# A change to a kernel

A Trainium2 kernel in raw Bass. Each change is traced through the code before it is run; then its result is given, and at the end why.

## The inputs

From the reference program:

~~~python
D_MODEL = 1024
BATCH = 1
SEQ = 256
DEPTH = 1
DEC_BATCH = 1
DEC_SEQ = 512
PAST_LEN = 128
DIFF_HEADS = 4
DIFF_HEAD_DIM = 64
DIFF_WIDTH = DIFF_HEADS * 2 * DIFF_HEAD_DIM
NA_HEADS = 8
NA_HEAD_DIM = 64
NA_WIDTH = NA_HEADS * NA_HEAD_DIM
GRID_W = 64
NA_WIN_ROWS = 8
NA_WIN_COLS = 16
NA_QCB = NA_WIN_COLS
NA_KCB = 2 * NA_WIN_COLS
NA_NCB = GRID_W // NA_QCB
GATE_WIDTH = 2 * D_MODEL
IN_SPLITS = [DIFF_WIDTH, 2 * DIFF_WIDTH, 3 * DIFF_WIDTH, 3 * DIFF_WIDTH + NA_WIDTH, 3 * DIFF_WIDTH + 2 * NA_WIDTH, 3 * DIFF_WIDTH + 3 * NA_WIDTH]
IN_WIDTH = 3 * DIFF_WIDTH + 3 * NA_WIDTH + GATE_WIDTH
T5_BUCKETS = 32
T5_MAX_DIST = 128
Q_BLOCK = 128
N_EXPERTS = 16
EXPERT_FF = 2816
CAPACITY_FACTOR = 2
EPS = 1e-6
kernel_name = "hybrid_diffattn_natten_ec_encoder"
_drawn_inputs = setup_inputs
def setup_inputs(seed: int = 0) -> dict:
    key = jax.random.key(seed)
    ks = jax.random.split(key, 24)
    f32 = jnp.float32
    def nrm(k, shape, scale):
        return scale * jax.random.normal(k, shape, f32)
    def gain(k, shape):
        return 1.0 + 0.02 * jax.random.normal(k, shape, f32)
    return {
        "x_prompt": nrm(ks[0], (BATCH, SEQ, D_MODEL), 1.0),
        "x_sample": nrm(ks[1], (DEC_BATCH, DEC_SEQ, D_MODEL), 1.0),
        "norm1_g": gain(ks[2], (DEPTH, D_MODEL)),
        "w_in": nrm(ks[3], (DEPTH, D_MODEL, IN_WIDTH), D_MODEL ** -0.5),
        "diff_q_norm": gain(ks[4], (DEPTH, DIFF_HEAD_DIM)),
        "diff_k_norm": gain(ks[5], (DEPTH, DIFF_HEAD_DIM)),
        "lambda_q1": nrm(ks[6], (DEPTH, DIFF_HEAD_DIM), 0.1),
        "lambda_k1": nrm(ks[7], (DEPTH, DIFF_HEAD_DIM), 0.1),
        "lambda_q2": nrm(ks[8], (DEPTH, DIFF_HEAD_DIM), 0.1),
        "lambda_k2": nrm(ks[9], (DEPTH, DIFF_HEAD_DIM), 0.1),
        "diff_subln_g": gain(ks[10], (DEPTH, 2 * DIFF_HEAD_DIM)),
        "rel_bias": nrm(ks[11], (T5_BUCKETS, DIFF_HEADS), 0.2),
        "na_q_norm": gain(ks[12], (DEPTH, NA_HEAD_DIM)),
        "na_k_norm": gain(ks[13], (DEPTH, NA_HEAD_DIM)),
        "na_rpb": nrm(ks[14], (DEPTH, NA_HEADS, 2 * NA_WIN_ROWS - 1, 2 * NA_WIN_COLS - 1), 0.2),
        "w_branch_diff": nrm(ks[15], (DEPTH, DIFF_WIDTH, D_MODEL), DIFF_WIDTH ** -0.5),
        "w_branch_na": nrm(ks[16], (DEPTH, NA_WIDTH, D_MODEL), NA_WIDTH ** -0.5),
        "w_out": nrm(ks[17], (DEPTH, D_MODEL, D_MODEL), D_MODEL ** -0.5),
        "norm2_g": gain(ks[18], (DEPTH, D_MODEL)),
        "w_router": nrm(ks[19], (DEPTH, D_MODEL, N_EXPERTS), D_MODEL ** -0.5),
        "w_expert_gate": nrm(ks[20], (DEPTH, N_EXPERTS, D_MODEL, EXPERT_FF), D_MODEL ** -0.5),
        "w_expert_up": nrm(ks[21], (DEPTH, N_EXPERTS, D_MODEL, EXPERT_FF), D_MODEL ** -0.5),
        "w_expert_down": nrm(ks[22], (DEPTH, N_EXPERTS, EXPERT_FF, D_MODEL), EXPERT_FF ** -0.5),
    }
def setup_inputs(seed=0):
    import zlib
    import numpy as np
    out = dict(_drawn_inputs(seed))
    spreads = {}
    factors = {'norm1_g': 2.838,
     'diff_q_norm': 4.521,
     'diff_k_norm': 3.909,
     'lambda_q1': 3.732,
     'lambda_k2': 8.0,
     'diff_subln_g': 4.205,
     'na_q_norm': 8.0,
     'na_k_norm': 8.0,
     'na_rpb': 2.69,
     'norm2_g': 3.677}
    for name, (base, spread) in spreads.items():
        noise = np.random.default_rng([zlib.crc32(name.encode()), seed]).standard_normal(out[name].shape)
        drawn = base * np.exp(spread * noise) if base else spread * noise
        out[name] = __import__('jax').numpy.asarray(drawn.astype(out[name].dtype))
    for name, factor in factors.items():
        out[name] = (out[name] * factor).astype(out[name].dtype)
    return out
~~~

## The kernel

This version passes the check below. Parts that the changes do not touch are left out, as marked.

~~~python
import math
from contextlib import ExitStack
import concourse.bass as bass
from concourse import mybir
P = 128
D = 1024
SP_, SS = 256, 512
N = SP_ + SS
NT = N // P
KD = D // P
HW = 512
FF = 2816
E = 16
HF = FF // 2
QF = FF // 4
# ... lines 16 to 20 left out
LAM0 = 0.8 - 0.6 * math.exp(0.0)
# ... lines 22 to 33 left out
AX = mybir.AxisListType
C_ID, C_TOK, C_SLOT, C_POW = 0, 128, 134, 198
C_W = C_POW + 64
R_G1, R_GAIN, R_G2, R_RT = 0, KD, KD + 8, 2 * KD + 8
R_W = R_RT + KD * E
UNIT = 4 * 512
CHUNKS = []
for _stage, _kinds in (("pd", ("q", "k", "v")), ("pn", ("q", "k", "v")),
                       ("g", ("gate_d0", "br_d0", "gate_d1", "br_d1", "gate_n0", "br_n0", "gate_n1", "br_n1")),
                       ("o", ("out0", "out1"))):
    for _kind in _kinds:
        _at = CHUNKS[-1][2] + CHUNKS[-1][3] if CHUNKS else 0
        CHUNKS.append((_stage, _kind, _at, 1 if _kind[:2] == "br" else 2))
# ... lines 47 to 52 stand in the diff
    XU += [("gate", _q, 0), ("gate", _q, 1)]
    if _q == 2:
        XU += [("down", 0, _c) for _c in range(4)]
# ... lines 56 to 62 left out
def after(kind, part, c=1):
# ... lines 64 to 72 left out
def encoder(nc, x_prompt, x_sample, x_turned, w_in, vectors, lambdas, bias_diff, bias_prompt, bias_sample, w_branch_diff, w_branch_na,
            w_out, norm2_g, w_expert_gate, w_expert_up, w_expert_down, consts, y_prompt, y_sample):
    ctx = ExitStack()
    with ctx:
# ... lines 77 to 79 left out
        def sem(name):
            return ctx.enter_context(nc.semaphore(name))
        cst = at("cst", 0, C_W)
        rows = at("rows", 264, R_W)
        small = at("small", 416, 320)
        wrt_v = rows[:, R_RT:R_RT + KD * E].rearrange("p (k e) -> p k e", k=KD)
# ... lines 86 to 93 left out
        hTh = at("hT_high", 7104, 6144, dt=F32R).rearrange("p (k n) -> p k n", k=KD)
        hTl = at("hT_low", 13248, 6144, dt=F32R).rearrange("p (k n) -> p k n", k=KD)
        wraw = at("w_raw", 19392, 2 * UNIT).rearrange("p (b k n) -> p b k n", b=2, k=4)
        wh = at("w_high", 23488, 2 * UNIT, dt=F32R).rearrange("p (b k n) -> p b k n", b=2, k=4)
        wl = at("w_low", 27584, 2 * UNIT, dt=F32R).rearrange("p (b k n) -> p b k n", b=2, k=4)
        qT = at("qT", 31680, 3072).rearrange("p (c n) -> p c n", c=4)
        kT = [at(f"kT{r}", off, 3072).rearrange("p (c n) -> p c n", c=4) for r, off in enumerate((34752, 49280))]
# ... lines 101 to 112 left out
        xT = at("xT", 31680, KD * N).rearrange("p (k n) -> p k n", k=KD)
        junk = at("junk", 37824, 1024)
        lamv = at("lamv", 49024, 256).rearrange("p (v d) -> p v d", v=4)
# ... lines 116 to 142 left out
        xTh = at("xT_high", 25536, KD * CAP, dt=F32R)
        xTl = at("xT_low", 26304, KD * CAP, dt=F32R)
# ... lines 145 to 151 left out
        ident = cst[:, C_ID:C_ID + 128]
        tokid = cst[:, C_TOK:C_TOK + NT]
        slot1 = cst[:, C_SLOT:C_SLOT + 64]
        mhalf = cst[:, C_POW:C_POW + 64]
# ... lines 156 to 164 left out
        lam = small[:, 160:164]
        gains = rows[:, R_GAIN:R_GAIN + 8]
        g1 = rows[:, R_G1:R_G1 + KD]
        g2 = rows[:, R_G2:R_G2 + KD]
# ... lines 169 to 173 left out
        zero = small[0:E, 169:170]
        aff = small[:, 200:296].rearrange("p (t e) -> p t e", t=NT)
        PS = ctx.enter_context(nc.psum_tensor("PS", [P, 8, 512], F32))
# ... lines 177 to 184 stand in the diff
        s_vst = [sem(f"values_stored{half}") for half in range(2)]
        s_vw = [sem(f"value_windows_loaded{i}") for i in range(2)]
        s_pha = sem("act_done_with_stage")
        s_phd = sem("dve_done_with_stage")
        s_dv = sem("dve_chain")
        s_lam = sem("lambda_sums_ready")
        s_lae = sem("lambda_exps_ready")
        w_loaded = [sem(f"unit_loaded{b}") for b in range(2)]
        w_high = sem("unit_high_ready")
        w_split = sem("unit_split_ready")
        w_prod = sem("unit_tile_products")
        x_loaded = [sem(f"x_unit_loaded{b}") for b in range(RAWS)]
        x_high = sem("x_unit_high_ready")
        x_split = sem("x_unit_split_ready")
        x_used = sem("x_unit_used")
        sems = {}
        def S(stage, name):
            k = f"{stage}_{name}"
            if k not in sems:
                sems[k] = sem(k)
            return sems[k]
# ... lines 206 to 221 left out
        def product_done(eng, chunk, t):
            eng.wait_ge(w_prod, NT * (chunk[2] + chunk[3] - 1) + t + 1)
        OUT = UNITS - 4
        def out_done(eng, t, c):
            eng.wait_ge(w_prod, NT * OUT + 2 * OUT_ORDER.index((t, c)) + 2)
        def out_bank(t, c):
            return OUT_ORDER.index((t, c)) % 2
        def second_unit(br):
            return [c[2] for c in CHUNKS if c[0] == {"diff": "pn", "na": "g"}[br]][0] + 1
        def split_slot(n):
            return (wh_o[:, n - OUT - 2], wl_o[:, n - OUT - 2]) if n >= OUT + 2 else (wh[:, n % 2], wl[:, n % 2])
# ... lines 233 to 236 left out
        def _(sp):
            def src_of(stage, kind, u):
                if kind[:2] == "br":
                    return {"d": w_branch_diff, "n": w_branch_na}[kind[3]][int(kind[4])]
                if stage == "o":
                    return w_out[int(kind[3]), u]
                if stage == "g":
                    return w_in[6 + {"d": 0, "n": 2}[kind[5]] + int(kind[6]), u]
# ... lines 245 to 254 stand in the diff
                for u in range(max(u0, 2), u0 + nu):
                    sp.wait_ge(w_split, u - 1)
                    load_unit(u, src_of(stage, kind, u - u0))
                if kind == "gate_d0":
                    grid = v_dram.rearrange("(r c) n -> r c n", c=GW)
                    for half in range(2):
                        for t in range(2 + 2 * half, 4 + 2 * half):
                            sp.wait_ge(S("pn", "pused"), 2 * NT + V_ORDER["pn"].index(t) + 1)
                            sp.dma_start(v_dram[(t - 2) * P:(t - 1) * P, :], vv[:, t, :]
                                         ).then_inc(s_vst[half], 16)
                    for half, j in ((0, 0), (0, 1), (1, 0), (1, 1), (0, 2), (0, 3), (1, 2), (1, 3)):
                        c0 = WINDOWS[j]
# ... lines 267 to 279 stand in the diff
                    b = w % RAWS
                    if kind == "down":
                        f0, nf = DT[c]
                        src = w_expert_down[e, q, :, f0 * D:(f0 + nf) * D]
                        dst = xraw[:, b, 0:nf * D]
                    else:
                        src = (w_expert_gate if kind == "gate" else w_expert_up)[e, q, c]
                        dst = xraw[:, b, 0:4 * QF]
                    sp.dma_start(dst, src).then_inc(x_loaded[b], 16)
        @block.gpsimd
        def _(pool):
# ... lines 291 to 293 left out
                pool.dma_start(bias[:, h % 2, :], bias_diff[h]).then_inc(s_b[h % 2], 16)
            def load_prompt(i):
                pool.dma_start(bias_p[i], bias_prompt[i]).then_inc(S("na", f"bias_prompt{i}"), 16)
# ... lines 297 to 305 stand in the diff
            rsqrt(nrs, nss, NT, S("n1", "ss"), 1, S("n1", "rs"))
            def norm_rs(stage, jobs, w):
                for j in range(jobs):
                    rsqrt(rs[:, j % 4, 0:w], ss[:, j % 4, 0:w], w, S(stage, "ss"), j + 1, S(stage, "rs"))
            norm_rs("pd", 12, 8)
# ... lines 311 to 318 left out
            norm_rs("pn", 12, 8)
# ... lines 320 to 329 left out
            def parts(r, r3, t0, nt):
# ... lines 331 to 336 left out
                for m in range(3):
# ... lines 338 to 340 left out
                    if m < 2:
                        i.then_inc(S("rt", "pool"), 1)
                        pool.wait_ge(S("rt", "pool"), chain[0] + 1)
                        g.tensor_tensor(r, r, part, ALU.subtract).then_inc(S("rt", "pool"), 1)
# ... lines 345 to 354 left out
            for w in range(2):
                n = unit_width(w)
                pool.wait_ge(x_high, w + 1)
                nc.gpsimd.tensor_tensor(xl[:, w, 0:n], xraw[:, w, 0:n], xh[:, w, 0:n].bitcast(F32), ALU.subtract
# ... lines 359 to 366 left out
            def scatter(e):
                pool.wait_ge(S("x", "ye"), e + 2)
                for y, rows, idx in ((y_sample, ye[0:CS, :], idxs), (y_prompt, ye[CS:CAP, :], idxp)):
                    pool.indirect_dma_start(y, bass.IndirectOffsetOnAxis(ap=idx[:, e + 1:e + 2], axis=0), rows, None,
                                            compute_op=ALU.add).then_inc(S("x", "scattered"), 16)
                pool.wait_ge(S("x", "scattered"), 32 * (e + 1))
                pool.sem_inc(S("x", "ye_free"), 1)
            pool.sem_inc(S("x", "ye_free"), 2)
# ... lines 375 to 388 left out
            scatter(E - 1)
            pool.wait_ge(S("x", "xe"), 16 * (E + 1))
        @block.tensor
# ... lines 392 to 398 stand in the diff
                return mm(out, sl, mh, start=False, stop=last)
            def transposes(stage, jt, src, done):
                if jt >= 2:
                    pe.wait_ge(S(stage, "tev"), jt - 1)
                for c in range(4):
                    i = nc.tensor.transpose(PS[:, 6 + jt % 2, c * P:(c + 1) * P], src[:, c * P:(c + 1) * P], ident)
# ... lines 405 to 407 left out
            def chunk_product(chunks, c, u, t, sh, sl, bank_free):
                stage, kind, u0, nu = chunks[c]
                n = u0 + u
                tile = V_ORDER[stage][t] if kind == "v" else t
                if t == 0:
                    pe.wait_ge(w_split, n + 1)
                if u == 0:
                    bank_free(c, t)
                for k in range(4):
                    i = split_product(PS[:, t, :], sh[:, 4 * u + k, tile * P:(tile + 1) * P],
                                      sl[:, 4 * u + k, tile * P:(tile + 1) * P], wh[:, n % 2, k], wl[:, n % 2, k],
                                      u == 0 and k == 0, u == nu - 1 and k == 3)
                i.then_inc(w_prod, 1)
            def after_attention(br, t):
                pe.wait_ge(S(br, "biased" if t < 4 else "aT"), len(ATT[br]))
            def project(stage, before):
                chunks = [c for c in CHUNKS if c[0] == stage]
                steps = chunk_steps(chunks)
                def bank_free(c, t):
                    if c > 0:
# ... lines 428 to 444 stand in the diff
                        transposes(stage, jt, qn[:, jt % 2, :], "tr")
                        jt += 1
            def attend(br, stage, following):
                pe.wait_ge(S(stage, "tev"), 2 * NT)
# ... lines 449 to 452 left out
                for step in range(len(L) + 5):
                    if step < len(L):
# ... lines 455 to 458 left out
                        for m in range(nm):
# ... lines 460 to 462 left out
                            keys = kT[r][half, c, t0 * P:(t0 + nt) * P]
                            if br == "na" and t0 == 2:
                                keys = kT[r][:, c, SP_:N].rearrange("p (r c) -> p r c", c=GW)[
# ... lines 466 to 494 left out
                            i = nc.tensor.transpose(PS[:, 4 + a % 2, c * P:(c + 1) * P],
                                                    maps[:, a % 4, 0, c * P:(c + 1) * P], ident)
                        i.then_inc(S(br, "tr"), 1)
# ... lines 498 to 506 stand in the diff
                if c > 0:
                    kind = chunks[c - 1][1]
                    pe.wait_ge(S("g", "sig" if kind[:4] == "gate" else "mul"), NT * ((c - 1) // 2) + t + 1)
                else:
                    after_attention("na", t)
            def transpose_merged(j):
                t, q = j % NT, j // NT
                if j == 0:
                    pe.wait_ge(S("g", "tev"), 2 * NT)
                    pe.wait_ge(S("g", "mul"), 3 * NT)
                elif j >= NT:
                    pe.wait_ge(S("g", "mul"), 3 * NT + t + 1)
                if j >= 2:
                    pe.wait_ge(S("o", "tev"), j - 1)
# ... lines 521 to 524 left out
            for n, (c, u, t) in enumerate(chunk_steps(chunks)):
# ... lines 526 to 533 left out
                if kind == "gate_n1" and u == 1:
                    transpose_merged(t)
                if kind[:2] == "br" and u == 0 and t == 0:
                    pe.wait_ge(S("g", "tev"), NT if kind[3] == "d" else 2 * NT)
                sh, sl = (yTh, yTl) if kind[:2] == "br" else (hTh, hTl)
                if n >= START_EARLY:
# ... lines 540 to 543 left out
            def out_product(t, c, u, ks=range(4)):
# ... lines 545 to 548 left out
                if t == 0:
                    pe.wait_ge(w_split, OUT + 2 * c + u + 1)
                if c == 0:
                    pe.wait_ge(S("o", "tev"), u * NT + t + 1)
# ... lines 553 to 557 left out
                if ks[-1] == 3:
                    i.then_inc(w_prod, 1)
# ... lines 560 to 562 left out
            def transpose_x(t, halves=(0, 1)):
                for q in halves:
                    pe.wait_ge(S("o", "added"), OUT_ORDER.index((t, q)) + 1)
                    if t > 0:
                        pe.wait_ge(S("n2", "tev"), 2 * (t - 1) + q + 1)
# ... lines 568 to 573 left out
            def router_logits(t, ks=range(KD)):
# ... lines 575 to 577 left out
                for k in ks:
                    if k % 4 == 0:
                        pe.wait_ge(*((S("n2", "tev"), 2 * t + k // 4 + 1) if (t, k) != (NT - 1, 4) else
# ... lines 581 to 584 left out
            def transpose_aff(t):
                pe.wait_ge(S("rt", "aff"), t + 1)
                pe.wait_ge(*((S("rt", "copied"), t - 1) if t >= 2 else (S("o", "tev"), 2 * NT)))
# ... lines 588 to 666 left out
            xT = [a.rearrange("p (k s) -> p k s", k=KD) for a in (xTh, xTl)]
            hT = [a.rearrange("p (f s) -> p f s", f=FT) for a in (hidh, hidl)]
            with pe.Fori(0, E) as e:
                for w, (kind, q, c) in enumerate(XU):
                    b = w % SPLITS
                    pe.wait_ge(x_split, e * NXU + w + 1 + RAWS)
                    if kind == "down":
# ... lines 674 to 677 left out
                        for f in range(nf):
                            g = f0 + f
                            for half in range(2):
                                cols = slice(half * 512, (half + 1) * 512)
                                i = split_product(PS[0:CAP, 4 + half, :], hT[0][:, g, :], hT[1][:, g, :],
                                                  uh[:, f, cols], ul[:, f, cols], q == 0 and g == 0,
                                                  q == 1 and g == FT - 1)
                    else:
# ... lines 686 to 689 left out
                        for k in range(4):
                            for half in range(2):
                                cols = slice(half * QC, (half + 1) * QC)
                                i = split_product(PS[0:CAP, b0 + half, 0:QC], xT[0][:, 4 * c + k, :],
                                                  xT[1][:, 4 * c + k, :], uh[:, k, cols], ul[:, k, cols],
# ... lines 695 to 713 left out
        def _(act):
            a_ = nc.scalar.activation
            unit = [0]
# ... lines 717 to 738 stand in the diff
                    act.wait_ge(S("n1", "sq"), t)
                a_(junk, xv[:, t, :], ACT.Square, accum_out=nss[:, t:t + 1]).then_inc(S("n1", "sq"), 1)
# ... lines 741 to 748 stand in the diff
                a_(sq[:, j % 2, :], src, ACT.Square, scale=scale).then_inc(S(stage, "sq"), 1)
            def evac_t(stage, jt, g0):
                c, t = divmod(jt, NT)
                act.wait_ge(S(stage, "tr"), jt + 1)
                src = PS[:, 6 + jt % 2, :].rearrange("p (c n) -> p c n", c=4)
                gain = gains[:, g0 + c:g0 + c + 1]
                if c == 0 and stage == "pn" and t >= 2:
                    for row in range(2):
                        r = 2 * (t - 2) + row
                        into = qT[:, :, SP_:N].rearrange("p c (j r q) -> p c r j q", j=4, r=8)[:, :, r]
                        i = a_(into, src.rearrange("p c (r j q) -> p c r j q", r=2, j=4)[:, :, row], ACT.Copy,
                               scale=gain)
                elif c == 0:
                    i = a_(qT[:, :, t * P:(t + 1) * P], src, ACT.Copy, scale=gain)
                else:
                    for r in range(2):
                        rows = slice(64 * r, 64 * r + 64)
                        i = a_(kT[r][rows, :, t * P:(t + 1) * P], src[rows], ACT.Copy, scale=gain[rows])
                i.then_inc(S(stage, "tev"), 1)
            def project(stage, g0):
                chunks = [c for c in CHUNKS if c[0] == stage]
                jt = 0
                for c, (_, kind, u0, nu) in enumerate(chunks):
                    split_units(u0 + nu + 1)
                    for t in range(NT):
# ... lines 774 to 777 left out
                        if jt <= j - 2 and jt < 2 * NT:
                            evac_t(stage, jt, g0)
                            jt += 1
# ... lines 781 to 786 stand in the diff
                            square("yd", t, y_tok["diff"][:, t, :])
                    if kind != "v":
                        split_units(u0 + nu + 2)
                act.wait_ge(S(stage, "tev"), 2 * NT)
                act.sem_inc(s_pha, 1)
            def attend(br):
# ... lines 793 to 795 left out
                for step in range(len(L) + 5):
                    a = step
                    if step == len(L) + 1:
                        split_units(second_unit(br) + 1)
                    if a < len(L):
                        n = L[a][3] * P
                        act.wait_ge(S(br, "biased"), a + 1)
                        for m in range(nm):
                            v = maps[:, a % 4, m, 0:n]
                            i = a_(v, v, ACT.Exp, bias=mx[:, a % 4, m:m + 1], scale=-1.0,
# ... lines 806 to 808 left out
                    if 0 <= a < len(L):
# ... lines 810 to 813 left out
                        a_(turned[:, a % 2, 0:n], PS[:, 4 + a % 2, 0:n], ACT.Copy).then_inc(S(br, "aT"), 1)
                    a = step - 5
                    if br == "diff" and a >= 0:
                        h, qt, t0, nt = L[a]
                        act.wait_ge(S(br, "pv"), a + 1)
                        a_(y_tok[br][:, t0 + qt, h * P:(h + 1) * P], PS[:, 6 + a % 2, 0:P], ACT.Copy,
                           scale=ri[:, a % 8, 0:1]).then_inc(S(br, "out"), 1)
                act.wait_ge(S(br, "aT"), len(L))
                act.sem_inc(s_pha, 1)
            act.wait_ge(S("n1", "rs"), 1)
# ... lines 824 to 828 left out
            def high_t(stage, jt, dst, signal, val, gain=None):
                act.wait_ge(signal, val)
                src = PS[:, 6 + jt % 2, :].rearrange("p (c n) -> p c n", c=4)
                if len(dst.shape) == 4:
                    src = PS[:, 6 + jt % 2, :].rearrange("p (c r q) -> p c r q", c=4, r=8)
# ... lines 834 to 839 left out
            for c, (_, kind, u0, nu) in enumerate(chunks):
                split_units(u0 + nu + 1)
                if kind[:4] == "gate":
                    half = int(kind[6])
                    for t in range(NT):
# ... lines 845 to 847 left out
                        elif kind == "gate_n0":
                            dst = yTh[:, :, cols] if t < 2 else window_order(yTh[:, :, SP_:N])[:, :, t - 2]
# ... lines 850 to 855 left out
                        dst = mm_[:, t, half * 512:(half + 1) * 512] if kind[5] == "d" else sg_n[:, t, :]
                        a_(dst, PS[:, t, :], ACT.Sigmoid, scale=nrs[:, t:t + 1]).then_inc(S("g", "sig"), 1)
# ... lines 858 to 862 left out
            act.sem_inc(s_pha, 1)
# ... lines 864 to 866 left out
            act.wait_ge(w_split, UNITS)
            def square_x(t):
# ... lines 869 to 871 left out
                a_(tn[:, t % 2, :], xv[:, t, :], ACT.Square, accum_out=nss2[:, t:t + 1]).then_inc(S("n2", "sq"), 1)
            def turned_x(t, halves=(0, 1)):
                for q in halves:
# ... lines 875 to 877 left out
                    a_(tT[:, t % 2, 4 * q:4 * q + 4, :], PS[:, 2 + q, :].rearrange("p (k n) -> p k n", k=4), ACT.Copy
                       ).then_inc(S("n2", "tev"), 1)
# ... lines 880 to 901 left out
            def unit_high(e, w):
# ... lines 903 to 905 left out
                a_(xh[:, w % SPLITS, 0:n], xraw[:, w % RAWS, 0:n], ACT.Copy).then_inc(x_high, 1)
# ... lines 907 to 912 left out
            def misc_high(what, j, n, bank):
                act.wait_ge(S("x", "misc"), n)
                c0, w = (j * 4 * CAP, 4 * CAP) if what == "tokens" else (HR[j % 3][0] * CAP, HR[j % 3][1] * CAP)
                dst = xTh if what == "tokens" else hidh
                a_(dst[:, c0:c0 + w], PS[:, bank, 0:w], ACT.Copy).then_inc(S("x", "misc_high"), 1)
            for q in range(PRE):
                misc_high("tokens", q, q + 1, 6 + q)
            def expert_body(e, last):
                for u in range(NXU):
                    if u == 0:
                        act.wait_ge(x_used, e * NXU + SPLITS)
                        act.wait_ge(S("x", "ye_free"), e + 1)
                        a_(ye.rearrange("p (h d) -> p h d", h=2), PS[0:CAP, 4:6, :], ACT.Copy,
                           scale=gate_s[:, bass.ds(e, 1)]).then_inc(S("x", "ye"), 1)
                    kind, q, c = XU[u]
                    if kind == "gate" and c == 1:
# ... lines 929 to 931 left out
                        a_(sg.rearrange("p (h f) -> p h f", h=2), PS[0:CAP, 0:2, 0:QC], ACT.Silu
# ... lines 933 to 939 left out
                    elif not last:
# ... lines 941 to 946 left out
            a_(ye.rearrange("p (h d) -> p h d", h=2), PS[0:CAP, 4:6, :], ACT.Copy,
               scale=gate_s[:, E:E + 1]).then_inc(S("x", "ye"), 1)
        @block.vector
        def _(dve):
            v = nc.vector
            def link(ins):
                chain_count[0] += 1
                ins.then_inc(s_dv, 1)
                dve.wait_ge(s_dv, chain_count[0])
            unit = [0]
            def low(out, src, high):
                return v.tensor_tensor(out, src, high.bitcast(F32), ALU.subtract)
# ... lines 959 to 997 stand in the diff
                    dve.wait_ge(S(stage, "qn"), j - 3)
                link(v.tensor_reduce(ss[:, j % 4, 0:heads], sq[:, j % 2, :].rearrange("p (h d) -> p h d", h=heads),
                                     AX.X, ALU.add))
                mean_eps(ss[:, j % 4, 0:heads], ss[:, j % 4, 0:heads], hd, S(stage, "ss"))
            def scale_q(stage, j, dst, src, heads, hd):
                dve.wait_ge(S(stage, "rs"), j + 1)
                r = rs[:, j % 4, 0:heads].unsqueeze(2).to_broadcast((P, heads, hd))
                return v.tensor_tensor(dst.rearrange("p (h d) -> p h d", h=heads),
                                       src.rearrange("p (h d) -> p h d", h=heads), r, ALU.mult
                                       ).then_inc(S(stage, "qn"), 1)
            def scale_proj(stage, j):
# ... lines 1009 to 1012 left out
                v.scalar_tensor_tensor(qn[:, j % 2, :].rearrange("p (h d) -> p h d", h=8),
                                       PS[:, j % NT, :].rearrange("p (h d) -> p h d", h=8), nrs[:, j % NT:j % NT + 1],
                                       r, ALU.mult, ALU.mult).then_inc(S(stage, "qn"), 1)
                dve.wait_ge(S(stage, "qn"), j + 1)
                dve.sem_inc(S(stage, "pused"), 1)
# ... lines 1018 to 1021 left out
                    scale_q("yd", t - 1, y, y, 4, 128)
                if t == NT - 1:
                    y = y_tok["diff"][:, t, :]
                    scale_q("yd", t, y, y, 4, 128)
# ... lines 1026 to 1034 stand in the diff
                                scale_proj(stage, j - 1)
                        else:
                            tile = V_ORDER[stage][t]
                            product_done(dve, chunks[c], t)
                            v.tensor_scalar(vv[:, tile, :], PS[:, t, :], nrs[:, tile:tile + 1], None, ALU.mult
                                            ).then_inc(S(stage, "pused"), 1)
                            if stage == "pn":
# ... lines 1042 to 1047 stand in the diff
            def attend(br):
                L = ATT[br]
                nm = 2 if br == "diff" else 1
                maps = sT if br == "diff" else s_na
                for step in range(len(L) + 5):
                    a = step
                    if step == len(L) + 1:
                        split_units(second_unit(br) + 1)
                    if a < len(L):
# ... lines 1057 to 1061 left out
                        elif qt == 0 and br == "na":
# ... lines 1063 to 1067 left out
                        for m in range(nm):
                            i = v.tensor_tensor_reduce(
                                out=maps[:, a % 4, m, 0:n], in0=PS[:, nm * (a % (4 // nm)) + m, 0:n],
                                in1=table,
                                scale=-1.0, scalar=3.0e38, op0=ALU.add, op1=ALU.min,
# ... lines 1073 to 1079 left out
                    if br == "diff" and 0 <= a < len(L):
                        n = L[a][3] * P
                        dve.wait_ge(S(br, "exp"), a + 1)
                        link(v.reciprocal(ri[:, a % 8, :], sm[:, a % 4, :]))
# ... lines 1084 to 1089 left out
                    if br == "na" and 0 <= a < len(L):
                        h, qt, t0, nt = L[a]
                        dve.wait_ge(S(br, "pv"), a + 1)
                        v.tensor_scalar(y_tok[br][:, t0 + qt, h * 64:(h + 1) * 64], PS[:, 6 + a % 2, 0:64],
                                        ri[:, a % 8, 0:1], None, ALU.mult).then_inc(S(br, "out"), 1)
                dve.wait_ge(S(br, "out"), len(L))
                dve.sem_inc(s_phd, 1)
            dve.wait_ge(S("n1", "rs"), 1)
# ... lines 1098 to 1101 left out
            def low_t(stage, jt, dl, dh, gain=None):
                dve.wait_ge(S(stage, "high"), jt + 1)
                src = PS[:, 6 + jt % 2, :].rearrange("p (c n) -> p c n", c=4)
                if len(dl.shape) == 4:
                    src = PS[:, 6 + jt % 2, :].rearrange("p (c r q) -> p c r q", c=4, r=8)
# ... lines 1107 to 1111 left out
                i.then_inc(S(stage, "tev"), 1)
            def merged_low(j):
                t, q = j % NT, j // NT
                dst = (slice(None), slice(4 * q, 4 * q + 4), slice(t * P, (t + 1) * P))
                low_t("o", j, hTl[dst], hTh[dst])
            chunks = [c for c in CHUNKS if c[0] == "g"]
            for c, (_, kind, u0, nu) in enumerate(chunks):
# ... lines 1119 to 1129 left out
                if kind[:2] == "br":
                    half = int(kind[4])
                    for t in range(NT):
# ... lines 1133 to 1135 left out
                        if kind[3] == "d":
                            v.tensor_tensor(m, m, PS[:, t, :], ALU.mult).then_inc(S("g", "mul"), 1)
                        else:
                            g = sg_n[:, t, :]
                            link(v.tensor_tensor(g, g, PS[:, t, :], ALU.mult))
                            v.tensor_tensor(m, m, g, ALU.add).then_inc(S("g", "mul"), 1)
# ... lines 1142 to 1145 left out
            dve.sem_inc(s_phd, 1)
# ... lines 1147 to 1149 left out
            v.tensor_tensor(wrt_v, wrt_v, g2.unsqueeze(2).to_broadcast((P, KD, E)), ALU.mult).then_inc(S("rt", "weights"), 1)
# ... lines 1151 to 1153 left out
            def add_x(t, c):
# ... lines 1155 to 1158 left out
                v.tensor_tensor(xs, xs, PS[:, out_bank(t, c), :], ALU.add).then_inc(S("o", "added"), 1)
# ... lines 1160 to 1166 left out
            def softmax(t):
# ... lines 1168 to 1170 left out
                v.tensor_tensor(rmx[:, r], rmx[:, r], nrs2[:, r], ALU.mult).then_inc(S("rt", "shift"), 1)
                dve.wait_ge(S("rt", "exp"), t + 1)
                link(v.reciprocal(rrs[:, r], rsm[:, r]))
                v.tensor_scalar(aff[:, t, :], aff[:, t, :], rrs[:, r], None, ALU.mult).then_inc(S("rt", "aff"), 1)
# ... lines 1175 to 1180 left out
            def ranks(out, sel, cum, w):
                link(v.tensor_tensor(sel, out, zero.to_broadcast((E, w)), ALU.is_lt))
                link(v.tensor_tensor_scan(cum, one.to_broadcast((E, w)), sel, 0.0, ALU.mult, ALU.add))
                v.tensor_tensor(cum, cum, sel, ALU.mult).then_inc(S("rt", "rank"), 1)
# ... lines 1185 to 1245 left out
            for r in range(CS // 8):
                top_round(r == 0, SP_, N, work)
                if r == 0:
                    dve.sem_inc(x_split, 1)
# ... lines 1250 to 1264 left out
            def unit_low(e, w):
                n = unit_width(w)
                dve.wait_ge(x_high, e * NXU + w + 1)
                low(xl[:, w % SPLITS, 0:n], xraw[:, w % RAWS, 0:n], xh[:, w % SPLITS, 0:n]).then_inc(x_split, 1)
            def misc_low(what, j, n, n_high, bank):
# ... lines 1270 to 1272 left out
                low(dl[:, c0:c0 + w], PS[:, bank, 0:w], dh[:, c0:c0 + w]).then_inc(S("x", "misc_read"), 1)
# ... lines 1274 to 1346 left out
def kernel(**inputs):
# ... lines 1348 to 1362 left out
    vectors = np.zeros((P, R_W), np.float32)
    vectors[:, R_G1:R_G1 + KD] = one["norm1_g"].reshape(KD, P).T
    for i, name in enumerate(("diff_q_norm", "diff_k_norm", "diff_subln_g", "na_q_norm", "na_k_norm")):
        vectors[:, R_GAIN + i] = np.tile(one[name], P // one[name].shape[0])
# ... lines 1367 to 1386 left out
~~~

## The check

Each version is built for the chip and then run in the instruction-level simulator with its race detector on. The run must end, and the outputs must be finite and agree with the reference within bounds. A version can fail by a data race, a semaphore race, a deadlock, NaN or inf, wrong values, a read of memory that it has not written, or a refusal by the build. The simulator fills memory that was never written with NaN and refuses most reads of bytes that still belong to an earlier tile.

## Change 1, to the kernel above

~~~diff
--- before.py
+++ after.py
@@ -47,6 +47,7 @@
 UNITS = CHUNKS[-1][2] + CHUNKS[-1][3]
 OUT_ORDER = [(0, 0), (1, 0), (0, 1), (1, 1)] + [(_t, _c) for _t in range(2, NT) for _c in range(2)]
 START_EARLY = 5
+LAG = {"pd": 3, "pn": 2}
 V_ORDER = {"pd": [0, 1, 2, 3, 4, 5], "pn": [2, 3, 4, 5, 0, 1]}
 XU = []
 for _q in range(4):
@@ -177,8 +178,9 @@
         t_dram = nc.dram_tensor("t_dram", [N, D], F32, kind="Internal").ap()
         v_dram = nc.dram_tensor("v_dram", [SS, HW], F32, kind="Internal").ap()
         s_x = [sem(f"x_loaded{t}") for t in range(NT)]
-        s_xT = [sem(f"xT_loaded{i}") for i in range(4)]
+        s_xT = {i: sem(f"xT_loaded{i}") for i in range(2, 4)}
         s_cst = sem("constants_loaded")
+        s_rows = sem("vectors_loaded")
         s_lamv = sem("lambdas_loaded")
         s_kz = sem("keys_zeroed")
         s_b = [sem(f"bias_loaded{b}") for b in range(2)]
@@ -245,10 +247,14 @@
                 return w_in[{"pd": 0, "pn": 3}[stage] + "qkv".index(kind), u]
             def load_unit(n, src):
                 sp.dma_start(wraw[:, n % 2], src.rearrange("p (k c) -> p k c", k=4)).then_inc(w_loaded[n % 2], 16)
-            for u in range(2):
-                for i in (2 * u, 2 * u + 1):
-                    sp.dma_start(xT[:, 2 * i:2 * i + 2, :], x_turned[:, 2 * i:2 * i + 2, :]).then_inc(s_xT[i], 16)
-                load_unit(u, src_of("pd", "q", u))
+            sp.dma_start(rows, vectors).then_inc(s_rows, 16)
+            first = src_of("pd", "q", 0).rearrange("p (k c) -> p k c", k=4)
+            for k in range(4):
+                sp.dma_start(xT[:, k, :], x_turned[:, k, :]).then_inc(S("n1", f"xT_loaded{k}"), 16)
+                sp.dma_start(wraw[:, 0, k], first[:, k]).then_inc(S("n1", f"w_loaded{k}"), 16)
+            for i in range(2, 4):
+                sp.dma_start(xT[:, 2 * i:2 * i + 2, :], x_turned[:, 2 * i:2 * i + 2, :]).then_inc(s_xT[i], 16)
+            load_unit(1, src_of("pd", "q", 1))
             for t in range(NT):
                 sp.dma_start(xv[:, t, :], xsrc(x_prompt, x_sample, t)).then_inc(s_x[t], 16)
             for stage, kind, u0, nu in CHUNKS:
@@ -267,13 +273,13 @@
                         sp.wait_ge(s_vst[max(half, j // 2)], 32)
                         sp.dma_start(vw[j // 2][:, j % 2, half, :], grid[4 * half:4 * half + 4, c0:c0 + 32, :]
                                      ).then_inc(s_vw[j // 2], 16)
-                if kind == "out0":
+                if kind == "gate_n1":
                     sp.wait_ge(S("g", "yn_t"), NT)
                     for t in range(NT):
                         sp.dma_start(xv[:, t, :], xsrc(x_prompt, x_sample, t)).then_inc(s_x[t], 16)
             stage_done(sp, 6)
             sp.wait_ge(S("o", "m_t"), 2 * NT)
-            sp.wait_ge(w_high, UNITS)
+            sp.wait_ge(w_high, UNITS - 1)
             with sp.Fori(0, E) as e:
                 for w, (kind, q, c) in enumerate(XU):
                     sp.wait_ge(x_split, e * NXU + w + 1)
@@ -297,9 +303,13 @@
             def load_sample(h):
                 pool.wait_ge(S("na", "biased"), 4 * (h % 2) + 4 if h < 2 else 16 + 4 * (h - 1))
                 pool.dma_start(bias_w[:, h % 2, :], bias_sample[h]).then_inc(S("na", f"bias_sample{h % 2}"), 16)
+            pool.wait_ge(S("n1", "tev"), 4)
+            pool.dma_start(cst, consts).then_inc(s_cst, 16)
+            pool.dma_start(lamv, lambdas).then_inc(s_lamv, 16)
+            pool.wait_ge(S("n1", "tev"), KD)
             load_diff(0)
             load_diff(1)
-            pool.wait_ge(s_cst, 32)
+            pool.wait_ge(s_cst, 16)
             def rsqrt(out, in_, w, wait, val, done):
                 pool.wait_ge(wait, val)
                 nc.gpsimd.tensor_tensor(out, in_, mhalf[:, 0:w], ALU.pow).then_inc(done, 1)
@@ -392,7 +402,6 @@
         def _(pe):
             mm = nc.tensor.matmul
             pe.sem_inc(x_used, SPLITS)
-            pe.wait_ge(s_cst, 32)
             def split_product(out, sh, sl, mh, ml, first, last):
                 mm(out, sh, mh, start=first, stop=False)
                 mm(out, sh, ml, start=False, stop=False)
@@ -428,17 +437,25 @@
                         pe.wait_ge(S(stage, "pused"), NT * (c - 1) + t + 1)
                     elif before is not None:
                         after_attention(before, t)
-                    elif t == 0:
-                        pe.wait_ge(S("n1", "tev"), 4)
+                if before is None:
+                    for k in range(4):
+                        pe.wait_ge(S("n1", "tev"), k + 1)
+                        pe.wait_ge(S("n1", "w_low"), k + 1)
+                        for t in range(NT):
+                            i = split_product(PS[:, t, :], hTh[:, k, t * P:(t + 1) * P], hTl[:, k, t * P:(t + 1) * P],
+                                              wh[:, 0, k], wl[:, 0, k], k == 0, False)
+                            if k == 3:
+                                i.then_inc(w_prod, 1)
+                    pe.wait_ge(s_cst, 16)
                 done_at, jt = [], 0
                 for n, (c, u, t) in enumerate(steps):
                     if before is None and (c, u, t) == (0, 1, 0):
                         pe.wait_ge(S("n1", "tev"), KD)
-                    if before is None or n >= START_EARLY:
+                    if n >= (NT if before is None else START_EARLY):
                         chunk_product(chunks, c, u, t, hTh, hTl, bank_free)
                     if u == 1 and c < 2:
                         done_at.append(n)
-                    while jt < len(done_at) and n >= done_at[jt] + 2:
+                    while jt < len(done_at) and n >= done_at[jt] + LAG[stage]:
                         if jt == 0 and before is not None:
                             pe.wait_ge(S(before, "out"), len(ATT[before]))
                         pe.wait_ge(S(stage, "qn"), jt + 1)
@@ -498,9 +515,9 @@
                     if step >= len(L):
                         chunk_product(chunks, 0, 0, step - len(L), hTh, hTl, lambda c, t: after_attention(br, t))
             project("pd", None)
-            pe.wait_ge(s_kz, 2)
             attend("diff", "pd", "pn")
             project("pn", "diff")
+            pe.wait_ge(s_kz, 2)
             attend("na", "pn", "g")
             chunks = [c for c in CHUNKS if c[0] == "g"]
             def g_bank_free(c, t):
@@ -717,22 +734,22 @@
             def split_units(upto):
                 while unit[0] < min(upto, UNITS):
                     n = unit[0]
-                    act.wait_ge(w_loaded[n % 2], 16 * (n // 2 + 1))
+                    act.wait_ge(w_loaded[n % 2], 16 * ((n + 1) // 2))
                     if n >= OUT + 2:
                         act.wait_ge(s_phd, 6)
                     elif n >= 2:
                         act.wait_ge(w_prod, NT * (n - 1))
                     a_(split_slot(n)[0], wraw[:, n % 2], ACT.Copy).then_inc(w_high, 1)
                     unit[0] += 1
-            for dst, src in ((rows, vectors), (cst, consts)):
-                act.dma_start(dst, src).then_inc(s_cst, 16)
-            act.dma_start(lamv, lambdas).then_inc(s_lamv, 16)
-            act.wait_ge(s_cst, 32)
+            act.wait_ge(s_rows, 16)
             for k in range(KD):
-                act.wait_ge(s_xT[k // 2], 16)
+                act.wait_ge(*((S("n1", f"xT_loaded{k}"), 16) if k < 4 else (s_xT[k // 2], 16)))
                 a_(hTh[:, k, :], xT[:, k, :], ACT.Copy, scale=g1[:, k:k + 1]).then_inc(S("n1", "high"), 1)
-                if k % 4 == 3:
-                    split_units(k // 4 + 1)
+                if k < 4:
+                    act.wait_ge(S("n1", f"w_loaded{k}"), 16)
+                    a_(wh[:, 0, k], wraw[:, 0, k], ACT.Copy).then_inc(S("n1", "w_high"), 1)
+            unit[0] = 1
+            split_units(2)
             for t in range(NT):
                 act.wait_ge(s_x[t], 16)
                 if t > 0:
@@ -741,8 +758,6 @@
             act.wait_ge(S("n1", "sq"), NT)
             act.wait_ge(S("n1", "high"), KD)
             act.sem_inc(s_pha, 1)
-            act.wait_ge(s_lam, 1)
-            a_(lam[:, 2:4], lam[:, 0:2], ACT.Exp).then_inc(s_lae, 1)
             def square(stage, j, src, scale=1.0):
                 if j >= 2:
                     act.wait_ge(S(stage, "ss"), j - 1)
@@ -781,6 +796,9 @@
                     while c == 1 and jt < 2 * NT:
                         evac_t(stage, jt, g0)
                         jt += 1
+                    if stage == "pd" and c == 1:
+                        act.wait_ge(s_lam, 1)
+                        a_(lam[:, 2:4], lam[:, 0:2], ACT.Exp).then_inc(s_lae, 1)
                     if kind == "v" and stage == "pn":
                         act.wait_ge(S("pn", "ss"), 2 * NT)
                         for t in range(NT):
@@ -959,39 +977,44 @@
             def split_units(upto):
                 while unit[0] < min(upto, UNITS):
                     n = unit[0]
-                    dve.wait_ge(w_high, n + 1)
+                    dve.wait_ge(w_high, n)
                     high, lows = split_slot(n)
                     low(lows, wraw[:, n % 2], high).then_inc(w_split, 1)
                     unit[0] += 1
             dve.sem_inc(x_split, RAWS - 1)
-            dve.wait_ge(s_cst, 32)
+            dve.wait_ge(s_rows, 16)
             def mean_eps(out, in_, w, done):
                 return v.tensor_scalar(out, in_, 1.0 / w, EPS, ALU.mult, ALU.add).then_inc(done, 1)
             for k in range(KD):
                 dve.wait_ge(S("n1", "high"), k + 1)
                 v.scalar_tensor_tensor(hTl[:, k, :], xT[:, k, :], g1[:, k:k + 1], hTh[:, k, :].bitcast(F32), ALU.mult,
                                        ALU.subtract).then_inc(S("n1", "tev"), 1)
-                if k % 4 == 3:
-                    split_units(k // 4 + 1)
+                if k < 4:
+                    dve.wait_ge(S("n1", "w_high"), k + 1)
+                    low(wl[:, 0, k], wraw[:, 0, k], wh[:, 0, k]).then_inc(S("n1", "w_low"), 1)
+            dve.wait_ge(S("n1", "w_low"), 4)
+            dve.sem_inc(w_split, 1)
+            unit[0] = 1
+            split_units(2)
             dve.wait_ge(S("n1", "sq"), NT)
             mean_eps(nss, nss, D, S("n1", "ss"))
             dve.wait_ge(S("n1", "tev"), KD)
             dve.sem_inc(s_phd, 1)
-            for r in range(2):
-                v.memset(kT[r][64 * (1 - r):64 * (2 - r)], 0.0).then_inc(s_kz, 1)
-            dve.wait_ge(s_lamv, 16)
-            for m in range(2):
-                i = v.tensor_tensor(lamv[:, 2 * m, :], lamv[:, 2 * m, :], lamv[:, 2 * m + 1, :], ALU.mult)
-            link(i)
-            for m in range(2):
-                i = v.tensor_reduce(lam[:, m:m + 1], lamv[:, 2 * m, :], AX.X, ALU.add)
-            i.then_inc(s_lam, 1)
-            dve.wait_ge(s_lam, 1)
+            dve.wait_ge(s_cst, 16)
             for c, s_ in ((0, 0.125), (2, 1.0 - LAM0), (3, 0.125)):
                 i = v.tensor_scalar(gains[:, c:c + 1], gains[:, c:c + 1], s_, None, ALU.mult)
-            dve.wait_ge(s_lae, 1)
-            link(v.scalar_tensor_tensor(lam[:, 0:1], lam[:, 3:4], LAM0, lam[:, 2:3], ALU.subtract,
-                                        ALU.subtract))
+            def lambda_sums():
+                dve.wait_ge(s_lamv, 16)
+                for m in range(2):
+                    i = v.tensor_tensor(lamv[:, 2 * m, :], lamv[:, 2 * m, :], lamv[:, 2 * m + 1, :], ALU.mult)
+                link(i)
+                for m in range(2):
+                    i = v.tensor_reduce(lam[:, m:m + 1], lamv[:, 2 * m, :], AX.X, ALU.add)
+                i.then_inc(s_lam, 1)
+            def lambda_factor():
+                dve.wait_ge(s_lae, 1)
+                link(v.scalar_tensor_tensor(lam[:, 0:1], lam[:, 3:4], LAM0, lam[:, 2:3], ALU.subtract,
+                                            ALU.subtract))
             def reduce_sq(stage, j, heads, hd):
                 dve.wait_ge(S(stage, "sq"), j + 1)
                 if j >= 4:
@@ -1026,9 +1049,12 @@
             def project(stage):
                 chunks = [c for c in CHUNKS if c[0] == stage]
                 for c, (_, kind, u0, nu) in enumerate(chunks):
-                    split_units(u0 + nu + 1)
+                    if (stage, c) != ("pd", 0):
+                        split_units(u0 + nu + 1)
                     for t in range(NT):
                         j = NT * c + t
+                        if (stage, c, t) == ("pd", 0, 3):
+                            split_units(u0 + nu + 1)
                         if c < 2:
                             reduce_sq(stage, j, 8, 64)
                             if t > 0:
@@ -1042,6 +1068,10 @@
                                 norm_y(t)
                     if c < 2:
                         scale_proj(stage, NT * c + NT - 1)
+                        if stage == "pd":
+                            (lambda_sums, lambda_factor)[c]()
+                        else:
+                            v.memset(kT[c][64 * (1 - c):64 * (2 - c)], 0.0).then_inc(s_kz, 1)
                         split_units(u0 + nu + 2)
                 dve.wait_ge(S(stage, "pused"), 3 * NT)
                 dve.sem_inc(s_phd, 1)
~~~

### Trace

1. Hunks in order.
- `LAG`: transpose delay 3 for pd, 2 for pn.
- Semaphores: `s_xT` becomes a dict for 2 and 3; `s_rows` is new; `S("n1", ...)` adds xT_loaded0-3, w_loaded0-3, w_high, w_low.
- SP: loads `rows`, then `xT` and unit 0 slice by slice; unit 1 follows.
- SP: the second `xv` load moves from "out0" to "gate_n1"; the tail waits `w_high` for UNITS-1.
- Pool: loads `cst` and `lamv`; waits `tev` KD before the bias loads.
- PE: start wait removed; unit 0 runs k-outer over banks 0-5; `LAG`; the `s_kz` wait moves.
- ACT: unit 0 split by slices, new `w_loaded` count, lambda exp moved.
- DVE: the same slices, `w_high` count, lambda parts moved, `kT` memsets moved into pn, one split delayed to t=3.

2. Do the new load counts match? Unit 0 no longer increments `w_loaded[0]`. ACT waits `16 * ((n + 1) // 2)`: n=1 needs 16 on slot 1 (unit 1). n=2 needs 16 on slot 0 (unit 2, its first). n=3 needs 32 on slot 1, n=4 needs 32 on slot 0. In general an odd n has (n+1)/2 loads behind it and an even n has n/2. All agree, and each wait covers every load issued in that slot so far.

3. `w_high` loses unit 0's increment. DVE waits `w_high, n`: unit 1 needs 1, unit 2 needs 2. The SP tail needs UNITS-1, exactly the number of units whose pass through `split_units` increments it. `w_split` keeps its count: `dve.wait_ge(S("n1", "w_low"), 4)` and then `dve.sem_inc(w_split, 1)`. The increment is a sequencer instruction, and the Trainium skill warns that such an increment can fire before earlier engine work completes. Here the preceding wait is on the completion increments of the four lows themselves, so that hazard is closed.

4. Can SP overwrite `wraw[:, 0]` with unit 2 too soon? It waits `w_split, 1`. That follows four `w_low`, each after `w_high` k+1 from ACT, so both readers have finished. ACT then rewrites `wh[:, 0]` for n=2 after `w_prod` 6. PE's new loop increments `w_prod` at k==3 for each of six t, so 6 means every unit 0 matmul has completed. DVE rewrites `wl[:, 0]` only after `w_high` 2, behind that same wait.

5. First PE loop, k=0: it waits `tev` 1 and `w_low` 1. `tev` follows `high`, so `hTh[:, 0]` and `hTl[:, 0]` are written; `w_low` 1 covers `wh[:, 0, 0]` and `wl[:, 0, 0]`. At k=3 the counts are 4 and 4. Six accumulation groups are open together, which could spoil each other's bits under the zero-region rule of the Trainium skill's PSUM page. Each t has its own bank, `PS[:, t, :]`, and `first` is set once per bank, so nothing is cleared midway. Unit 1 then passes first=False, last at k=3. The order from `chunk_steps` is left out; the guard `n >= NT` fits a unit-by-unit order, as does the `(0, 1, 0)` test beside it.

6. Operands: `first[:, k]` is [128, 512] into `wraw[:, 0, k]`, [128, 512]; `xT[:, k, :]` is [128, 768]. The DVE subtract reads SBUF at full partitions. All legal. ACT reads `g1` after `s_rows` 16, and DVE waits `s_rows` too.

7. Who reads `cst` before it lands? PE uses `ident` only in transposes, after `pe.wait_ge(s_cst, 16)`. Pool uses `mhalf` after `s_cst` 16. DVE waits too. Pool's DMA waits `tev` 4, which depends only on SP, ACT and DVE, so PE's wait after its k loop forms no cycle. `lamv` is waited for by `lambda_sums`.

8. `gains` are now scaled just before pd. ACT reads them in `evac_t` after `tr`, which follows PE's `qn` wait and so a later DVE instruction's completion. On DVE's strict FIFO that chain puts the scaling first.

9. Lambda order, run by hand. DVE ends chunk 0 with `scale_proj` 5, then `lambda_sums`. ACT at c==1 drains `evac_t` to jt=11, then waits `s_lam` 1 and runs the exp. DVE at c=1 does `scale_proj` 11 first, then waits `s_lae`. Does ACT's drain need anything behind that wait? tr 12 comes at n=23+3=26. PE steps 24-26 need `w_split` 5, issued by DVE at the start of c=1, and `pused` 7 to 9, all before `lambda_factor`. No cycle. The write of `lam[:, 0:1]` follows ACT's read of `lam[:, 0:2]` through `s_lae`.

10. Delayed split at t=3. Unit 2 is needed by PE at n=12. Jt=0 is transposed at n=9 on `qn` 1; DVE gives it at t=1 after sq 2, from product n=7. `scale_proj(2)` at t=3 may need tr 1, also from n=9. At t=3 `split_units(3)` waits `w_high` 2, and ACT did unit 2 at its c=0 start on `w_prod` 6. ACT's `evac_t(0)` at j=2 waits tr 1 from n=9, which requires only unit 1. Then jt=2 at n=11 needs tev 1 and qn 3, both available. At n=12 `w_split` 3 and `pused` 1 are in hand. The chain advances. Unit 4 on ACT needs `w_prod` 18, and PE steps 12-17 need `pused` up to 6 and tev up to 4 (jt=5 at n=14), given by ACT's j=5 work. No stall there.

11. `kT` memsets. In pn, c=0 clears `kT[0][64:128]`, c=1 clears `kT[1][0:64]`. `evac_t` writes `kT[r][64r:64r+64]`, the other half, so no overlap. `kT[0]` lies over `xT`, whose readers were long done. DVE reaches pn only after `dve.wait_ge(S(br, "out"), len(L))` in diff. PE waits `s_kz` 2 before na, and neither memset waits for anything after it.
Does diff read those halves unzeroed? It uses `kT[r][half, c, ...]`; the definition of `half` is left out. The separate full `kT[r][:, c, SP_:N]` for na suggests `half` restricts the partitions in diff, but the printed lines do not settle it.

12. Early `xv` load. SP at gate_n1 waits `yn_t` NT, as before, but less product progress is now implied: u=OUT-2 waits `w_split` OUT-3, so products only through OUT-6. `xv`'s offset is left out, so what shares its bytes is not shown. The `yn_t` wait names the na tokens as the guarded neighbour. Deadlock? gate_n1's units are loaded before the wait, and `br` products for n wait `tev` 2*NT, so the na transposes precede br_n0, and their units are already loaded. No cycle.

13. Weighing: every printed count, order and operand closes. Two open places rest on left-out lines: `half` in diff and `xv`'s neighbours. The riskiest new access is the `xv` load beside the running g stage, held by `sp.wait_ge(S("g", "yn_t"), NT)`. The forecast is a pass.

Verdict before the run: it passes the check (chance of passing: 77 in 100).

### Result

The version passed the check. It also gave the right result on a Trainium2 chip.

## Why change 1 passed

A near version deadlocked:

~~~text
DeadlockException: Deadlock detected!
simulate(): machine quiescent with 52 timeline(s) still parked — deadlock:
  core 0 I-231: parked on SemWait { wait: SyncWait { sync_type: semaphore, id: 125, ant_name: Some("unit_high_ready"), wait_mode: sem_ge_imm, wait_value: Some(28), wait_reg: None }, receive_overhead_ns: 0 }
  core 0 I-4219: parked on SemWait { wait: SyncWait { sync_type: semaphore, id: 224, ant_name: Some("rt_G"), wait_mode: sem_ge_imm, wait_value: Some(1), wait_reg: None }, receive_overhead_ns: 29 }
~~~

From that version to this one:

~~~diff
--- before.py
+++ after.py
@@ -274,5 +274,5 @@
                         sp.dma_start(vw[j // 2][:, j % 2, half, :], grid[4 * half:4 * half + 4, c0:c0 + 32, :]
                                      ).then_inc(s_vw[j // 2], 16)
-                if kind == "out0":
+                if kind == "gate_n1":
                     sp.wait_ge(S("g", "yn_t"), NT)
                     for t in range(NT):
@@ -280,5 +280,5 @@
             stage_done(sp, 6)
             sp.wait_ge(S("o", "m_t"), 2 * NT)
-            sp.wait_ge(w_high, UNITS)
+            sp.wait_ge(w_high, UNITS - 1)
             with sp.Fori(0, E) as e:
                 for w, (kind, q, c) in enumerate(XU):
~~~

The riskiest point is a count. ACT now writes unit 0 with `a_(wh[:, 0, k], ...)`, which increments `S("n1", "w_high")`, and then sets `unit[0] = 1`. So `w_high` no longer gets unit 0's increment. `CHUNKS` gives 6 units for pd, 6 for pn, 12 for g and 4 for o, so UNITS is 28 and `w_high` ends at 27. DVE's waits fit because they became `dve.wait_ge(w_high, n)`, at most 27. `sp.wait_ge(w_high, UNITS - 1)` keeps SP right.

The near version still had `sp.wait_ge(w_high, UNITS)`. Its message shows I-231 parked on "unit_high_ready" with wait value 28, which nothing can reach. The message names no engine, but among the printed waits on `w_high` only SP's asks for 28. SP then never enters its expert loop, so no expert weights load; the "rt_G" wait and the other parked timelines are likely downstream. In the kernel before the change, unit 0 passed through `split_units`, so 28 was reached.

The deciding rule, that a wait needs at least that many increments, comes from the code and the message. The other differing line, the "out0" gate, does not bear on this: the earlier passing kernel also had it.

The trace in hindsight. The forecast was right, and step 3 decided it: "The SP tail needs UNITS-1" is 27, against the near version's 28. Recounted: the load counts of step 2, the matmul counts of steps 4 and 5, the lag positions of steps 9 and 10 (n=9, 11, 14, 26), and step 12's last product, unit 18. Steps 11 and 12 rested on left-out lines: `half` in diff attention and `xv`'s neighbours. Step 5 rested on the unseen order from `chunk_steps`. The checker's pass settles those doubts for the simulator; the chip run gave the right result.

To carry over. When a change moves one unit of a counted series to its own semaphores, recount every wait on the old semaphore, including a final wait on another engine far from the edit.
